# A change to a kernel

A Trainium2 kernel in raw Bass. Each change is traced through the code before it is run; then its result is given, and at the end why.

## The inputs

From the reference program:

~~~python
D_MODEL = 1024
BATCH = 1
SEQ = 256
DEPTH = 2
GRID_W = 64
N_MEM = 256
EPS = 1e-6
POOL_WIDTH = D_MODEL // 2
POOL_GROUPS = 4
POOL_GROUP_W = POOL_WIDTH // POOL_GROUPS
POOL_WINDOWS = (2, 4, 8, 16)
MLA_HEADS = 8
MLA_NOPE = 64
MLA_ROPE = 32
MLA_V = 64
MLA_QK = MLA_NOPE + MLA_ROPE
Q_LORA = D_MODEL // 4
KV_LORA = D_MODEL // 8
ROPE_THETA = 10000.0
Q_BLOCK = 128
W_IN_EVEN = POOL_WIDTH + Q_LORA + KV_LORA + MLA_ROPE
MIX_EVEN = POOL_WIDTH + MLA_HEADS * MLA_V
NA_HEADS = 16
NA_HEAD_DIM = 64
NA_KH = 8
NA_KW = 16
NA_WIDTH = NA_HEADS * NA_HEAD_DIM
MEM_HEADS = 4
MEM_HEAD_DIM = D_MODEL // MEM_HEADS
D_FF = 4 * D_MODEL
N_A = DEPTH // 2
N_B = DEPTH - N_A
D_FF_2 = 2816
D_RNN = 1280
N_GATE_BLOCKS = 5
GATE_BW = D_RNN // N_GATE_BLOCKS
CONV_WIDTH = 4
LRU_C = 8.0
N_HEADS = 16
HEAD_DIM = D_MODEL // N_HEADS
DILATION_PAIRS = ((128, 1), (512, 4), (2048, 16))
N_GROUPS = len(DILATION_PAIRS)
DEEPNORM_ALPHA = float((2 * DEPTH) ** 0.25)
LN_EPS = 1e-5
NEG_INF = -1e30
def setup_inputs(seed=0):
    out = dict(first_inputs(seed))
    for name, value in second_inputs(seed + 1).items():
        if name != "x":
            out[name + "_2"] = value
    return out
def setup_inputs(seed=0):
    import zlib
    import numpy as np
    out = dict(_drawn_inputs(seed))
    spreads = {}
    factors = {'mix_norm_g': 3.968,
     'xattn_norm_g': 8.0,
     'mem_q_g': 8.0,
     'mem_tok_norm_g': 8.0,
     'mem_k_g': 8.0,
     'pool_scale': 4.604,
     'q_lora_g': 8.0,
     'kv_lora_g': 8.0,
     'mla_q_g': 8.0,
     'mla_k_g': 8.0,
     'na_q_g': 8.0,
     'na_k_g': 8.0,
     'na_rpb': 5.233,
     'rg_conv_b_2': 5.529,
     'rg_gate_b_2': 45.699}
    for name, (base, spread) in spreads.items():
        noise = np.random.default_rng([zlib.crc32(name.encode()), seed]).standard_normal(out[name].shape)
        drawn = base * np.exp(spread * noise) if base else spread * noise
        out[name] = __import__('jax').numpy.asarray(drawn.astype(out[name].dtype))
    for name, factor in factors.items():
        out[name] = (out[name] * factor).astype(out[name].dtype)
    return out
~~~

## The kernel

This version passes the check below. Parts that the changes do not touch are left out, as marked.

~~~python
from contextlib import ExitStack
import numpy as np
import concourse.bass as bass
from concourse import mybir
F32 = mybir.dt.float32
F32R = mybir.dt.float32r
ALU = mybir.AluOpType
ACT = mybir.ActivationFunctionType
AX = mybir.AxisListType
P = 128
S = 256
D = 1024
# ... lines 13 to 16 left out
NA_HEADS = 16
# ... lines 18 to 33 left out
RING = 4
# ... lines 35 to 41 left out
for _l in (0, 1):
    if _l == 1:
        STREAM += [("na_q", 8, 1024, 8), ("na_k", 8, 1024, 8), ("na_v", 8, 1024, 4), ("out_o", 8, 1024, 8)]
# ... lines 45 to 66 left out
UNIT0 = starts(STREAM)
ACC0 = starts(STREAM, 3)
UNITS = {row[0]: row[1] for row in STREAM}
CHUNKS = {row[0]: row[3] for row in STREAM}
# ... lines 71 to 97 left out
CCOL = starts(CONSTS := [("ident", 128), ("ones", 128), ("pick2", 30), ("pick1", 15), ("rot", 96), ("namask", 64),
                         ("cos", 256), ("sin", 256)])
NCONST = sum(n for _, n in CONSTS)
class Pos:
    def __init__(self, base, i=0, per=0):
        self.base, self.i, self.per = base, i, per
    def __call__(self, k=0):
        if isinstance(self.i, int):
            return self.base + k + self.i * self.per
        return self.i * self.per + (self.base + k)
    def shift(self, k):
        return Pos(self.base + k, self.i, self.per)
    def slot(self):
        return self.base % RING
    def laps(self):
        return Pos(self.base // RING + 1, self.i, self.per // RING)()
# ... lines 114 to 128 left out
def build(nc, dram, out):
    ctx = ExitStack()
    with ctx:
# ... lines 132 to 145 left out
        big = sb("big", [P, 40, S])
# ... lines 147 to 151 left out
        def chunks(t, k, n):
            return t[:, k:k + n, :].rearrange("p k s -> p (k s)")
# ... lines 154 to 376 left out
        def _(sp):
# ... lines 378 to 390 left out
            for name, n, width, _ in STREAM:
                size = 4 if n % 4 == 0 and name != "dq" else n
                for k, i in turns(sp, n, size, first=1):
                    for j in range(size):
                        u = Pos(UNIT0[name] + k + j, i, size)
                        if u.base < 2:
                            continue
                        if u.base >= RING:
                            sp.wait_ge(lo_split, u(1 - RING))
                        if name == "rg":
                            kind, nth = RG_ORDER[k + j]
                            source = dram["rg_" + kind][nth, :, :]
                        elif name == "dq":
                            source = dram[name][query_chunk(k + j), :, :]
                        elif name == "kv_v2":
                            source = dram["kv_v"][4 + k + j, :, :]
                        else:
                            source = dram[name][Pos(k + j, i, size)(), :, :]
                        sp.dma_start(raw[:, u.slot(), 0:width], source).then_inc(raw_landed[u.slot()], 16)
                        if name == "na_q" and k + j == 0:
                            at = CCOL["namask"]
                            for r in range(GRID_H):
                                sp.dma_start(na_mask[32 * r:32 * r + 32].rearrange("p (t c) -> p t c", t=2),
                                             dram["consts"][0:GRID_W, at:at + GRID_W].rearrange("(t p) c -> p t c", t=2)
                                             ).then_inc(mask_landed, 16)
                        if name == "na_k" and k + j < 7:
                            heads = [k + j]
                        elif name == "out_o" and k + j >= 4:
                            heads = {4: (7,), 5: (8, 9), 6: range(10, NA_HEADS)}.get(k + j, ())
                        else:
                            heads = []
                        for h in heads:
                            if h >= 4:
                                sp.wait_ge(bias_masked, h - 3)
                            for r in range(GRID_H):
                                at = (GRID_H - 1 - r) * GRID_W
                                sp.dma_start(na_stage[h % 4][32 * r:32 * r + 32].rearrange("p (t k) -> p t k", t=2),
                                             dram["rpb"][h, :, at:at + S].rearrange("(t p) k -> p t k", t=2)
                                             ).then_inc(bias_landed[h % 4], 16)
                        if u.base == RING:
                            sp.dma_start(con[:, :], dram["consts"]).then_inc(consts_loaded, 16)
                        if u.base == RING + 4:
                            sp.dma_start(par[:, few:], dram["params"][:, few:]).then_inc(more_loaded, 16)
                            sp.dma_start(chunks(x, 0, 8), dram["x"]).then_inc(more_loaded, 16)
            for m in range(DC):
                sp.wait_ge(ln_out, 5 * DC + m + 1)
                sp.dma_start(out[:, m, :], x[:, m, :]).then_inc(stored, 16)
            sp.wait_ge(stored, 16 * DC)
        @block_.tensor
        def _(pe):
            def three(o, lhs_hi, lhs_lo, rhs_hi, rhs_lo, start, stop):
                nc.tensor.matmul(o, lhs_hi, rhs_hi, start=start, stop=False)
                nc.tensor.matmul(o, lhs_hi, rhs_lo, start=False, stop=False)
                return nc.tensor.matmul(o, lhs_lo, rhs_hi, start=False, stop=stop)
            def by_high(b, lhs_hi, both, start):
                nc.tensor.matmul(pt[:, b, :], lhs_hi, both.rearrange("p t s -> p (t s)"), start=start, stop=False)
            def by_low(b, lhs_lo, both, stop):
                return nc.tensor.matmul(pt[:, b, 0:S], lhs_lo, both[:, 0, :], start=False, stop=stop)
            def abreast(name, wait_src, kq, wide, last, begin=0, bank0=0, both=None, src=None):
                pe.wait_ge(*wait_src(kq))
                w = slice(kq * P, kq * P + P)
                if both is not None:
                    for j in range(begin, wide):
# ... lines 454 to 456 left out
                        by_high(bank0 + j, w_hi[:, u % RING, w], both, kq == 0)
                for j in range(begin, wide):
# ... lines 459 to 463 left out
                    if both is not None:
                        mm = by_low(bank0 + j, w_lo[:, u % RING, w], both, last)
                    else:
                        mm = three(pt[:, bank0 + j, 0:S], w_hi[:, u % RING, w], w_lo[:, u % RING, w],
# ... lines 468 to 486 left out
            def project(name, kc, src, wait_src=None, after=None, each=None, first_k=0, pending=0,
                        follows=False, wide=2, whole=False, high=None, shift=None, begun=0, bank0=0):
                u0, m0, m_n = UNIT0[name], ACC0[name], CHUNKS[name]
                upm = 2 if kc > 11 else 1
                nb = 4
                kpu = kc // upm
# ... lines 493 to 499 left out
                if upm == 1 and wait_src:
# ... lines 501 to 504 left out
                    for kq in range(1 if high else begun, kc):
                        abreast(name, wait_src, kq, wide, kq == kc - 1, bank0=bank0, both=both_of(0, kq),
# ... lines 507 to 513 left out
                for k, i in turns(pe, m_n, size, first=1, last=1):
                    for j in range(size):
# ... lines 516 to 518 left out
                        b = bank0 + (k + j) % nb
                        if k + j >= nb or follows:
                            pe.wait_ge(acc_free, m(1 - nb))
                        for h in range(upm):
                            u = Pos(u0 + (k + j) * upm + h, i, size * upm)
# ... lines 524 to 552 left out
            def project_tokens(name, within=None, bank0=0, src=None):
                u0, halves = UNIT0[name], CHUNKS[name] // 2
                high, low = src or ins
                for n in range(halves):
                    pe.wait_ge(acc_free, ACC0[name] + 2 * n - 2)
                    for q in range(4):
                        u = u0 + 4 * n + q
                        pe.wait_ge(lo_split, u + 1)
                        for kk in range(2):
                            k = 2 * q + kk
                            w = slice(kk * 512, kk * 512 + 512)
                            for t in range(2):
                                ts = slice(t * P, t * P + P)
                                o = pt[:, bank0 + 2 * n + t, :]
# ... lines 567 to 588 left out
            def vec_sum_of(name, c):
                pe.wait_ge(vec_sq, VEC0[name] + c + 1)
                sq = y[:, c % 8, :]
                if c < 8:
                    h, heads = ((2 * c, con[:, CCOL["pick2"] + 14:CCOL["pick2"] + 16]) if name == "na"
# ... lines 594 to 598 left out
                    for t in range(2):
                        for k, part in enumerate(parts):
                            mm = nc.tensor.matmul(pt[:, 7, HEADS * t + h:HEADS * t + h + n],
                                                  part[:, t * P:t * P + P], heads,
# ... lines 603 to 629 left out
            def attend(name, heads, score, turn, value, first=None):
                h0 = HEAD0[name]
                for s in range(heads + 3):
                    if first:
                        first(s)
                    if s < heads:
# ... lines 636 to 638 left out
                    if 2 <= s < heads + 2:
# ... lines 640 to 881 left out
            def na_scores(p):
                if p == 0:
                    pe.wait_ge(vec_normed, PAIR0["na"] + 2)
                if p == 1:
                    pe.wait_ge(acc_free, ACC0["na_v"] + 2)
# ... lines 887 to 916 left out
            def out_o_abreast(k):
                if k == 0:
                    pe.wait_ge(biased, NA_HEADS - 2)
                abreast("out_o", from_act("na"), k, 2, False, bank0=4, both=act_both[:, k])
            project_tokens("na_v", within=in_values)
            pe.wait_ge(pads_zeroed, 1)
            na_scores(2)
            for p in range(PAIRS):
                na_turn(2 * p)
                if p == 0:
                    pe.wait_ge(acc_free, ACC0["na_v"] + 4)
# ... lines 928 to 930 left out
                for k in {4: (0,), 5: (1, 2), 6: (3, 4), 7: (5,)}.get(p, ()):
# ... lines 932 to 934 left out
            project("out_o", 8, acts, from_act("na"), begun=7, bank0=4)
# ... lines 936 to 978 left out
            def later_values(first, last):
                for i in range(first, last):
# ... lines 981 to 985 left out
                    tokens = (in_lo if part == 1 else in_hi)[:, k, t * P:t * P + P]
                    mm = nc.tensor.matmul(pt[:, t, :], tokens, weight, start=(k == 0 and part == 0),
# ... lines 988 to 1034 left out
            project_tokens("kv_v", bank0=4)
# ... lines 1036 to 1123 left out
            dil_value(6)
            pe.wait_ge(max_ready, h0 + HEADS)
            for k in range(3):
                do_abreast(k)
            dil_turn(14)
            do_abreast(3)
            dil_turn(15)
            do_abreast(4)
            dil_value(7)
            do_abreast(5)
            do_abreast(6)
            into_layer_norm("do", 8, from_act("dil"), 4, first_k=DC, wide=3, begun=7)
            swiglu(1, 1, "ln4", 5)
        @block_.scalar
        def _(act):
            links = [0]
            def link(ins):
                links[0] += 1
                ins.then_inc(act_step, 1)
                act.wait_ge(act_step, links[0])
            def split(u):
                if u.base >= TOTAL:
                    return
                w = slice(0, WIDTH[u.base])
                act.wait_ge(raw_landed[u.slot()], 16 * u.laps() if isinstance(u.i, int) else u.laps() * 16)
# ... lines 1149 to 1155 stand in the diff
                    for j in range(size):
# ... lines 1157 to 1163 stand in the diff
            def mix_high(k):
                nc.scalar.activation(act_hi[:, MIX0_AT + k, :], x[:, k, :], ACT.Copy,
                                     scale=gain("mix0", k)).then_inc(in_hi_ready, 1)
            def mem_high(n):
                act.wait_ge(mem_landed[n], 16)
                for k in (2 * n, 2 * n + 1):
                    nc.scalar.activation(in_hi[:, k, :], spare[:, k, :], ACT.Copy,
                                         scale=gain("mt", k)).then_inc(in_hi_ready, 1)
            def half_units(part):
                w = slice(512 * part, 512 * part + 512)
                for u in range(2):
                    act.wait_ge(raw_landed[u] if part else half_landed[u], 16)
                    nc.scalar.activation(w_hi[:, u, w], raw[:, u, w], ACT.Copy
                                         ).then_inc(hi_split if part else half_high, 1)
            def mem_squares(n):
                for k in (2 * n, 2 * n + 1):
                    nc.scalar.activation(y[:, k, :], spare[:, k, :], ACT.Square).then_inc(mem_squared, 1)
            def next_input(name):
                def go(m):
                    k = m.base
                    act.wait_ge(acc_free, ACC0[PRODUCER[name]] + k + 1)
                    nc.scalar.activation(in_hi[:, k, :], x[:, k, :], ACT.Copy,
                                         scale=1.0 if name == "b2" else gain(name, k)).then_inc(in_hi_ready, 1)
                return go
            def rms_root(name):
# ... lines 1189 to 1214 left out
            def vec_roots(name, width, rows=0):
                act.wait_ge(vec_sum, VEC0[name] + (16 if rows else 8))
                if rows:
                    act.wait_ge(heads_wide_ready, 2)
                    nc.scalar.activation(all_rstd[0:rows], pt[0:rows, 6, 0:S], ACT.Sqrt, bias=eps[0:rows],
                                         scale=1.0 / width)
                h = MEM_HEADS if rows == 0 else rows
                nc.scalar.activation(q_rstd[:, :, 0:h],
                                     pt[:, 7, 0:2 * HEADS].rearrange("p (t h) -> p t h", t=2)[:, :, 0:h],
                                     ACT.Sqrt, bias=eps, scale=1.0 / width).then_inc(vec_root, 1)
            def attend(name, heads, exps, width, out_of):
                h0 = HEAD0[name]
                for s in range(1, heads + 4):
                    if s <= heads:
# ... lines 1229 to 1238 left out
                    if 2 <= s < heads + 2:
# ... lines 1240 to 1243 left out
                        nc.scalar.activation(probs_t(h)[:, 0:width], pt[:, 6, 0:width], ACT.Copy
                                             ).then_inc(turned_copied, 1)
            def exps_plain(h):
                for t in range(2):
                    e = nc.scalar.activation(probs(h)[:, t * S:t * S + S], pt[:, h % 4, t * S:t * S + S], ACT.Exp,
                                             scale=q_rstd[:, t, h:h + 1], bias=nmax[h % 2][:, t:t + 1], accum_out=esum[h % 2][:, t:t + 1])
                return e
            def na_exps(h):
                act.wait_ge(max_ready, HEAD0["na"] + h + 1)
                if h >= 4:
                    act.wait_ge(probs_turned, HEAD0["na"] + h - 3)
                for t in range(2):
                    sums_t = na_sums[h % 4][:, t * NA_KEYS:t * NA_KEYS + NA_KEYS]
                    e = nc.scalar.activation(na_window(h, t), sums_t.rearrange("p (r c) -> p r c", r=GRID_H), ACT.Exp,
                                             bias=na_nmax[h % 4][:, t:t + 1], accum_out=na_esum[h % 4][:, t:t + 1])
                e.then_inc(exp_ready, 1)
            def na_copy(h):
                act.wait_ge(probs_turned, HEAD0["na"] + h + 1)
                act.wait_ge(heads_out, HEAD0["na"] + h // 2 * 2)
                nc.scalar.activation(na_probs_t(h), pt[:, NA_TURN_BANK[h % 2], :], ACT.Copy).then_inc(turned_copied, 1)
            def na_high(p):
                act.wait_ge(heads_out, HEAD0["na"] + 2 * p + 2)
                nc.scalar.activation(grid_rows(act_hi[:, p, :]), na_out(p), ACT.Copy).then_inc(act_hi_ready, 1)
            def na_attend():
                na_exps(2)
                na_exps(3)
                for p in range(PAIRS):
                    na_copy(2 * p)
# ... lines 1272 to 1277 stand in the diff
                na_high(PAIRS - 1)
                split(Pos(UNIT0["na_v"] + 7 + RING))
            def dil_exps(h):
                v = dil_sums[h % 3]
                act.wait_ge(max_ready, HEAD0["dil"] + h + 1)
                for t, r in ((0, slice(0, P)), (1, slice(P, TRI))):
                    e = nc.scalar.activation(v[:, :, r], v[:, :, r], ACT.Exp, scale=-1.0, bias=dil_nmax[h % 4][:, t:t + 1],
                                             accum_out=dil_esum[h % 8][:, t:t + 1])
                e.then_inc(exp_ready, 1)
            def dil_copy(h):
                act.wait_ge(probs_turned, HEAD0["dil"] + h + 1)
                act.wait_ge(heads_out, HEAD0["dil"] + h // 2)
                nc.scalar.activation(dil_probs_t(h), pt[:, 6, 0:TRI], ACT.Copy).then_inc(turned_copied, 1)
            def query_half(n):
                act.wait_ge(unit_used, UNIT0["dq"] + n + 1)
                nc.scalar.activation(big[:, query_chunk(n), :], pt[:, query_bank(n), S:2 * S], ACT.Copy
                                     ).then_inc(half_copied, 1)
            def after_query(n):
                split(Pos(UNIT0["dq"] + n + RING))
            def dil_spread(p):
                act.wait_ge(heads_out, HEAD0["dil"] + p + 1)
                nc.scalar.activation(big[:, 8 + p, :], pt[:, 7, S:2 * S], ACT.Copy).then_inc(dil_wide, 1)
            def dil_high(p):
                act.wait_ge(dil_scaled, p + 1)
                nc.scalar.activation(act_hi[:, DC + p, :], big[:, p, :], ACT.Copy).then_inc(act_hi_ready, 1)
            def dil_attend():
# ... lines 1304 to 1350 left out
            split(Pos(2))
            mem_squares(1)
            mem_squares(2)
            split(Pos(3))
            mem_squares(3)
            units("mem_k", after=lambda m: rms_root("mt") if m.base == 4 else None)
# ... lines 1357 to 1365 left out
            units("mem_v", after=in_mem_v, hold=True)
            split(Pos(UNIT0["mem_v"] + 7 + RING))
# ... lines 1368 to 1370 left out
            units("in_t")
# ... lines 1372 to 1386 left out
            units("in_pool", after=latents)
# ... lines 1388 to 1453 left out
            split(Pos(UNIT0["uq"] + RING))
# ... lines 1455 to 1466 left out
            split(Pos(UNIT0["uq"] + RING + 1))
# ... lines 1468 to 1470 left out
            split(Pos(UNIT0["uq"] + RING + 2))
            mla_high(3)
            units("out_e", after=next_input("xa0"))
# ... lines 1474 to 1486 left out
            def memory_attention(l):
                units(f"mq{l}", after=queries_after(f"mq{l}", f"xa{l}", gained=True))
# ... lines 1489 to 1491 left out
                units(f"mo{l}", after=next_input(f"ff{l}"))
            def mlp(l):
                for h in range(2):
# ... lines 1495 to 1510 left out
                    else:
                        units(name, before=relu_half, after=relu_hi)
                    units(f"ff2_{l}{h}", upm=2, after=next_input(("mix1", "b2")[l]) if h == 1 else None)
            def first_units(name, before, after, middle):
                n, u0 = UNITS[name], UNIT0[name]
                for j in range(4):
                    split(Pos(u0 + j + RING))
                    if j == 0:
                        act.wait_ge(unit_used, u0 + 2)
                        before(Pos(0))
                        before(Pos(1))
                        middle()
                    if j == 2:
                        for m in range(2):
                            after(Pos(m))
                            act.wait_ge(unit_used, u0 + m + 3)
                            before(Pos(m + 2))
                after(Pos(2))
                after(Pos(3))
                for k, i in turns(act, n - 4, 4, last=1):
                    for j in range(4):
                        act.wait_ge(unit_used, Pos(u0 + 4 + k + j, i, 4)(1))
                        before(Pos(4 + k + j, i, 4))
                        split(Pos(u0 + 4 + k + j + RING, i, 4))
                        after(Pos(4 + k + j, i, 4))
            memory_attention(0)
            mlp(0)
            def keys_after(m):
                c = m.base + DC - 1
                act.wait_ge(acc_free, ACC0["na_q"] + c + 1)
                vec_square("na", c, 0)
            def values_after(m):
                if m.base == 0:
                    keys_after(Pos(DC))
                if m.base == 2:
                    vec_roots("na", 64, HEADS)
                if m.base == 4:
                    nc.scalar.activation(warm, eps, ACT.Exp)
                if m.base == 5:
                    na_exps(0)
                    na_exps(1)
            def half_of(name):
                def go(m):
                    if m.base >= 2:
                        act.wait_ge(acc_free, ACC0[name] + m.base - 1)
                    nc.scalar.activation(act_c[m.base % 2], pt[:, m.base % 4, S:2 * S], ACT.Copy
                                         ).then_inc(other_half, 1)
# ... lines 1558 to 1564 stand in the diff
                nc.scalar.activation(chunks(big, 16, 8)[:, 1024 * t + 512:1024 * t + 1024], pt[:, 2 + t, :], ACT.Copy,
                                     scale=rcol[:, t:t + 1]).then_inc(acc_free, 1)
            na_attend()
            units("out_o", after=next_input("xa1"))
            memory_attention(1)
            mlp(1)
            def ln_squares(n):
                def square(k):
                    nc.scalar.activation(spare[:, k, :], y[:, k, :], ACT.Square).then_inc(lnsq_ready, 1)
                def after(m):
                    if m.base == 0:
                        nc.scalar.activation(warm, eps, ACT.Sqrt)
                    if m.base == FIRST_MEAN:
                        for k in range(FIRST_MEAN + 1):
                            act.wait_ge(centred, (FIRST_MEAN + 1) * n + k + 1)
                            square(k)
                    if m.base > FIRST_MEAN:
                        act.wait_ge(acc_free, LN_ACC[n] + m.base + 1)
                        square(m.base)
                return after
            def layer_norm(n, held, last=False):
                act.wait_ge(var_done, n + 1)
                nc.scalar.activation(ln_rs, ln_var, ACT.Sqrt, bias=lneps).then_inc(ln_root, 1)
                act.wait_ge(rest_wide, n + 1)
                nc.scalar.activation(ln_rest_wide, pt[:, 7, 0:S], ACT.Copy).then_inc(rest_copied, 1)
                def shift(out, k):
                    return nc.scalar.activation(out[:, k, :], y[:, k, :], ACT.Identity, bias=gain("lnb", n * DC + k))
                for k in range(DC):
# ... lines 1593 to 1597 left out
                    if k == (1 if n == 3 else 5):
                        split(Pos(held))
                if n == 3:
                    split(Pos(held + 1))
                    split(Pos(held + 2))
# ... lines 1603 to 1605 left out
            def swiglu(l, f, n):
# ... lines 1607 to 1623 left out
                units(f"fi{l}{f}", before=half, after=after)
                units(f"fo{l}{f}", upm=2, after=ln_squares(n), hold=True)
# ... lines 1626 to 1664 left out
            for n, (kind, i) in enumerate(RG_ORDER):
# ... lines 1666 to 1676 left out
                split(Pos(u + RING))
# ... lines 1678 to 1683 left out
                if kind == "y" and i >= 3:
                    for k in {3: (0, 1), 4: (2, 3), 5: (4, 5)}.get(i, (i,)):
# ... lines 1686 to 1688 left out
            units("rg_out", after=ln_squares(1), hold=True)
# ... lines 1690 to 1692 left out
                nc.scalar.activation(big[:, 24 + m.base, :], pt[:, m.base % 4, S:2 * S], ACT.Copy,
                                     scale=k_scales[:, m.base:m.base + 1]).then_inc(other_half, 1)
            units("kv_k", before=key_half)
            units("kv_v")
            swiglu(1, 0, 3)
            act.wait_ge(ln_root, 4)
            act.dma_start(chunks(spare, 0, 8)[:, 0:3 * TRI], dram["dist"]).then_inc(dist_landed, 16)
            for q in (2, 3):
                split(Pos(UNIT0["kv_v2"] + q + RING))
            dil_attend()
            units("do", after=ln_squares(4), hold=True)
            layer_norm(4, UNIT0["do"] + 7 + RING)
            swiglu(1, 1, 5)
        @block_.vector
        def _(dve):
            v = nc.vector
            links = [0]
            def link(ins):
                links[0] += 1
                ins.then_inc(dve_step, 1)
                dve.wait_ge(dve_step, links[0])
            def split(u):
                if u.base >= TOTAL:
                    return
                w = slice(0, WIDTH[u.base])
# ... lines 1718 to 1724 stand in the diff
                    for j in range(size):
                        m = Pos((k + j) // upm, i, size // upm)
                        ends = j % upm == upm - 1
# ... lines 1728 to 1734 stand in the diff
                                dve.wait_ge(unit_used, Pos(u0 + k + j, i, size)(1))
                            after(m)
            def input_low(name, src):
                def go(m):
                    k = m.base
                    dve.wait_ge(in_hi_ready, IN0[name] + k + 1)
                    hi = in_hi[:, k, :].bitcast(F32)
                    if name != "b2":
                        e = v.scalar_tensor_tensor(out=in_lo[:, k, :], in0=src[:, k, :], scalar=gain(name, k),
                                                   in1=hi, op0=ALU.mult, op1=ALU.subtract)
                    else:
                        e = v.tensor_tensor(in_lo[:, k, :], src[:, k, :], hi, ALU.subtract)
                    e.then_inc(in_ready, 1)
                return go
            def mix_low(k):
                dve.wait_ge(in_hi_ready, IN0["mix0"] + k + 1)
                v.scalar_tensor_tensor(out=act_lo[:, MIX0_AT + k, :], in0=x[:, k, :], scalar=gain("mix0", k),
                                       in1=act_hi[:, MIX0_AT + k, :].bitcast(F32), op0=ALU.mult, op1=ALU.subtract
                                       ).then_inc(in_ready, 1)
            def rms_reciprocal(name):
                n = RMS.index(name)
                dve.wait_ge(root_ready, n + 1)
                v.reciprocal(rstd, root).then_inc(rstd_ready, 1)
                dve.wait_ge(rstd_ready, n + 1)
            def scaled_to(t, at, name, base=0):
                def go(m):
                    if m.base == 0 and name:
                        rms_reciprocal(name)
                    v.tensor_tensor(t[:, Pos(at + m.base, m.i, m.per)(), :], pt[:, m.base % 4, 0:S], rstd,
                                    ALU.mult).then_inc(acc_free, 1)
                return go
            def add_to_x(bank0=0):
                def go(m):
                    b = bank0 + m.base % 4
                    if m.base < DC - 1:
                        link(v.tensor_tensor(x[:, m(), :], x[:, m(), :], pt[:, b, S:2 * S], ALU.add))
                    v.tensor_tensor(x[:, m(), :], x[:, m(), :], pt[:, b, 0:S], ALU.add
                                    ).then_inc(acc_free, 1)
                return go
            def columns(name, nth):
                dve.wait_ge(cols_ready, nth)
                link(v.tensor_copy(rcol, pt[:, 5, 0:2 * P].rearrange("p (t c) -> p t c", t=2)[:, :, 0]))
            def vec_reciprocal(name, rows=0):
                dve.wait_ge(vec_root, ONCE[name])
                q = q_rstd[:, :, 0:rows if rows else MEM_HEADS]
                e = v.reciprocal(q, q)
                if rows:
                    e = v.reciprocal(all_rstd[0:rows], all_rstd[0:rows])
                e.then_inc(vec_rstd, 1)
                dve.wait_ge(vec_rstd, ONCE[name])
            def norm_pair(i, at, bank, factor):
                dve.wait_ge(spread, PAIR0["na"] + i + 1)
# ... lines 1787 to 1797 stand in the diff
                    if n >= by_dve:
                        continue
                    dve.wait_ge(unit_used, u0 + 4 * n + 4)
                    for t in range(2):
                        at = t * width + n * 512
                        if scaled:
                            e = v.tensor_scalar(dest[:, at:at + 512], pt[:, 2 * n + t, :], rcol[:, t:t + 1], None,
                                                ALU.mult)
                        else:
                            e = v.tensor_copy(dest[:, at:at + 512], pt[:, bank0 + 2 * n + t, :])
                        e.then_inc(acc_free, 1)
            def mem_k_norms(q):
                g = q - 1
                if 0 <= g < MEM_HEADS:
                    dve.wait_ge(hroot_ready, g + 1)
                    r = hroot[g % 2][:, 0:S]
                    link(v.reciprocal(r, r))
                    for c in range(2):
                        o = big[:, 24 + 2 * g + c, :]
                        e = v.scalar_tensor_tensor(out=o, in0=o, scalar=gain("mk", c), in1=r,
                                                   op0=ALU.mult, op1=ALU.mult)
                    e.then_inc(head_normed, 1)
            def attend(name, heads, maxes, norms, out_of, first=None):
                h0 = HEAD0[name]
                for s in range(heads + 4):
                    if first:
                        first(s)
                    if 2 <= s < heads + 2:
# ... lines 1826 to 1829 left out
                    if s < heads:
# ... lines 1831 to 1854 left out
                e.then_inc(biased, 1)
                dve.wait_ge(biased, h + 1)
                v.tensor_reduce(na_nmax[h % 4], na_sums[h % 4].rearrange("p (t k) -> p t k", t=2), AX.X, ALU.max,
                                negate=True).then_inc(max_ready, 1)
            def na_norms(h):
                dve.wait_ge(exp_ready, HEAD0["na"] + h + 1)
                v.reciprocal(na_esum[h % 4], na_esum[h % 4]).then_inc(na_inverse, 1)
                if h % 2:
                    return
                dve.wait_ge(na_inverse, h + 1)
                for t in range(2):
                    pr = na_window(h, t)
                    e = v.tensor_scalar(pr, pr, na_esum[h % 4][:, t:t + 1], None, ALU.mult)
                e.then_inc(even_normed, 1)
            def na_low(p):
                dve.wait_ge(act_hi_ready, ACT0["na"] + p + 1)
                v.tensor_tensor(grid_rows(act_lo[:, p, :]), na_out(p), grid_rows(act_hi[:, p, :]).bitcast(F32),
                                ALU.subtract).then_inc(act_ready, 1)
            def na_attend():
                for p in range(-1, PAIRS):
                    if p + 1 < PAIRS:
                        na_norms(2 * p + 2)
                        na_norms(2 * p + 3)
                    if p + 3 < PAIRS:
                        na_maxes(2 * p + 6)
# ... lines 1880 to 1885 stand in the diff
                dve.wait_ge(half_copied, HALF0["dq"] + n + 1)
                q = big[:, query_chunk(n), :]
                v.tensor_tensor(q, pt[:, query_bank(n), 0:S], q, ALU.add).then_inc(acc_free, 1)
            def after_query(n):
                split(Pos(UNIT0["dq"] + n + RING))
            def dil_min(h, groups, cols, scores, start, to):
                return v.tensor_tensor_reduce(out=dil_sums[h % 3][:, groups, cols], in0=scores, in1=dist[:, groups, cols],
                                              scale=-float(2.0 ** (-8.0 * (h + 1) / HEADS)), scalar=start,
                                              op0=ALU.add, op1=ALU.min, accum_out=to)
            def dil_first(h):
                dve.wait_ge(scores_first, h + 1)
                if h >= 3:
                    dve.wait_ge(group_sum, h - 2)
                dil_min(h, slice(0, 3), slice(0, P), pt[:, h % 2, 0:TRI].rearrange("p (g k) -> p g k", g=3), -NEG,
                        dil_nmax[h % 4][:, 0:1]).then_inc(max_first, 1)
            def dil_near(h):
                dve.wait_ge(scores_near, h + 1)
                dil_min(h, slice(0, 2), slice(P, TRI), pt[:, 2 + h % 2, :].rearrange("p (g k) -> p g k", g=2), -NEG,
                        dil_near_min[h % 4]).then_inc(max_near, 1)
            def dil_far(h):
                dve.wait_ge(scores_far, h + 1)
                dve.wait_ge(max_near, h + 1)
                dil_min(h, slice(2, 3), slice(P, TRI), pt[:, h % 2, 0:S].rearrange("p (g k) -> p g k", g=1),
                        dil_near_min[h % 4], dil_nmax[h % 4][:, 1:2]).then_inc(max_ready, 1)
            def dil_reciprocal(h):
# ... lines 1911 to 1920 left out
            def dil_attend():
                split(Pos(UNIT0["kv_v2"] + RING))
                split(Pos(UNIT0["kv_v2"] + RING + 1))
# ... lines 1924 to 1926 left out
                split(Pos(UNIT0["kv_v2"] + RING + 2))
                split(Pos(UNIT0["kv_v2"] + RING + 3))
# ... lines 1929 to 1932 left out
                for p in range(PAIRS - 1):
                    heads = (2 * p, 2 * p + 1)
                    query(3 * p + 3)
                    for h in heads:
                        dil_first(h)
                    for h in heads:
# ... lines 1939 to 1941 left out
                    for h in heads:
# ... lines 1943 to 1948 left out
                    for h in heads:
# ... lines 1950 to 1989 left out
            for u in range(2, RING):
                split(Pos(u))
# ... lines 1992 to 2026 left out
            units("mem_k", after=mem_k_after)
# ... lines 2028 to 2030 left out
            tokens("mem_v", mem_v, 1024, after_split=mem_k_norms, by_dve=1, hold=True)
            for k in range(DC):
                mix_low(k)
            split(Pos(UNIT0["mem_v"] + 7 + RING))
# ... lines 2035 to 2055 left out
            units("in_t", after=in_after)
# ... lines 2057 to 2086 left out
            tokens("in_pool", chunks(big, 0, 4), 512, after_split=latents, hold=True)
# ... lines 2088 to 2097 left out
            split(Pos(UNIT0["in_pool"] + 3 + RING))
# ... lines 2099 to 2163 left out
            split(Pos(UNIT0["uq"] + RING))
# ... lines 2165 to 2172 left out
            split(Pos(UNIT0["uq"] + RING + 1))
            mla_low(2)
            split(Pos(UNIT0["uq"] + RING + 2))
            mla_low(3)
            units("out_e", before=add_to_x(), after=input_low("xa0", x))
            def out_mem(h):
                return pt[:, 7 - 2 * (h % 2), :].rearrange("p (n s) -> p n s", n=2), act_hi[:, 2 * h:2 * h + 2, :], act_lo[:, 2 * h:2 * h + 2, :]
            def memory_attention(l):
                units(f"mq{l}", after=scaled_to(big, 0, f"xa{l}"))
                vec_reciprocal(f"mq{l}")
                attend(f"mem{l}", MEM_HEADS, maxes_plain, norms_full, out_mem)
                units(f"mo{l}", before=add_to_x(), after=input_low(f"ff{l}", x))
            def mlp(l):
                for h in range(2):
# ... lines 2187 to 2199 left out
                    if h == 0:
                        name = f"ff1_{l}{h}"
                        u0 = UNIT0[name]
                        for m in range(4):
                            if m % 2 == 0:
                                for j in (0, 1) if m == 0 else (2,):
                                    split(Pos(u0 + j + RING))
                            dve.wait_ge(unit_used, u0 + m + 1)
                            relu(Pos(m))
                        split(Pos(u0 + 3 + RING))
                        for k, i in turns(dve, UNITS[name] - 4, 4, last=1):
                            for j in range(4):
                                dve.wait_ge(unit_used, Pos(u0 + 4 + k + j, i, 4)(1))
                                relu(Pos(4 + k + j, i, 4))
                                split(Pos(u0 + 4 + k + j + RING, i, 4))
                    else:
                        units(f"ff1_{l}{h}", before=relu)
                    units(f"ff2_{l}{h}", upm=2, before=add_to_x(),
# ... lines 2218 to 2233 left out
            units("na_q", after=na_queries)
            def na_k_after(m):
                t = both_halves("na_k", m)
                v.tensor_tensor(big[:, 8 + m.base, :], t, rstd, ALU.mult).then_inc(acc_free, 1)
                if m.base == 0:
                    gains_scaled()
                if m.base == 1:
                    softplus_begun()
                if m.base == 2:
                    softplus_series((17, 15, 13, 11))
                if m.base == 3:
                    softplus_series((9, 7, 5, 3))
                if m.base == 4:
                    decays()
            units("na_k", after=na_k_after)
            columns("mix1", 3)
            dve.wait_ge(const_ready, 3)
            def after_values(q):
                if q == 2:
                    vec_reciprocal("na", HEADS)
                if q == 4:
                    for i in range(2):
                        norm_pair(i, 8, 4 + i, gain("nak"))
                if q == 5:
                    for i in range(2, 4):
                        norm_pair(i, 8, 4 + i, gain("nak"))
                    na_maxes(0)
# ... lines 2261 to 2267 stand in the diff
            mlp(1)
            def into_y(n):
                def go(m):
                    b = m.base
                    o = pt[:, b % 4, 0:S]
                    if b == 0 and n:
                        dve.wait_ge(ln_out, DC * n)
                    if b <= FIRST_MEAN:
                        e = v.scalar_tensor_tensor(out=y[:, b, :], in0=x[:, b, :], scalar=ALPHA, in1=o,
                                                   op0=ALU.mult, op1=ALU.add)
                    else:
                        e = v.tensor_tensor(y[:, b, :], y[:, b, :], o, ALU.add)
                    if b < DC - 1:
                        link(e)
                        e = v.tensor_tensor(y[:, b, :], y[:, b, :], pt[:, b % 4, S:2 * S], ALU.add)
                    e.then_inc(acc_free, 1)
                    if b == FIRST_MEAN:
                        dve.wait_ge(mean_ready, n + 1)
                        link(v.tensor_scalar(ln_shift, pt[:, 4, 0:S], -1.0 / (FIRST_MEAN * P), None, ALU.mult))
                        dve.wait_ge(acc_free, LN_ACC[n] + b + 1)
                        for k in range(b + 1):
                            v.tensor_tensor(y[:, k, :], y[:, k, :], ln_shift, ALU.add).then_inc(centred, 1)
                        for k in range(b + 1, DC):
                            e = v.scalar_tensor_tensor(out=y[:, k, :], in0=x[:, k, :], scalar=ALPHA, in1=ln_shift,
                                                       op0=ALU.mult, op1=ALU.add)
# ... lines 2293 to 2307 left out
            def layer_norm(n, held, last=False):
# ... lines 2309 to 2325 left out
                for k in range(DC + behind):
# ... lines 2327 to 2338 left out
                    if k == 4 and n == 3:
                        split(Pos(held))
                if n != 3:
                    split(Pos(held))
            def swiglu(l, f, n):
# ... lines 2344 to 2347 left out
                def halves(m):
# ... lines 2349 to 2357 left out
                units(name, before=halves)
                units(f"fo{l}{f}", upm=2, before=into_y(n), hold=True)
# ... lines 2360 to 2409 left out
            for n, (kind, i) in enumerate(RG_ORDER):
# ... lines 2411 to 2414 left out
                split(Pos(UNIT0["rg"] + n + RING))
# ... lines 2416 to 2428 left out
            units("rg_out", before=into_y_centred(1), hold=True)
# ... lines 2430 to 2436 left out
            units("kv_k", after=dil_keys)
            tokens("kv_v", chunks(big, 32, 8), 1024, scaled=False, bank0=4)
# ... lines 2439 to 2444 left out
            split(Pos(UNIT0["do"] + RING))
            for m in range(3, DC):
                dve.wait_ge(unit_used, UNIT0["do"] + m + 1)
                into_y_of_do(Pos(m))
                for k in (1, 2) if m == 3 else (m - 1,):
                    split(Pos(UNIT0["do"] + k + RING))
# ... lines 2451 to 2453 left out
        def _(pool):
# ... lines 2455 to 2507 left out
            for h in range(NA_HEADS):
# ... lines 2509 to 2529 left out
            for h in range(NA_HEADS - 5, NA_HEADS, 2):
# ... lines 2531 to 2640 left out
def windows(rpb):
    out = np.zeros((NA_HEADS, GRID_W, 2 * GRID_H - 1, GRID_W), np.float32)
# ... lines 2643 to 2647 left out
    return out.reshape(NA_HEADS, GRID_W, -1)
def pack(i):
# ... lines 2650 to 2662 left out
    w["na_q"], w["na_k"], w["na_v"] = stationary(qkv[:, :D]), stationary(qkv[:, D:2 * D]), moving(qkv[:, 2 * D:])
# ... lines 2664 to 2705 left out
~~~

## The check

Each version is built for the chip and then run in the instruction-level simulator with its race detector on. The run must end, and the outputs must be finite and agree with the reference within bounds. A version can fail by a data race, a semaphore race, a deadlock, NaN or inf, wrong values, a read of memory that it has not written, or a refusal by the build. The simulator fills memory that was never written with NaN and refuses most reads of bytes that still belong to an earlier tile.

## Change 1, to the kernel above

~~~diff
--- before.py
+++ after.py
@@ -1149,7 +1149,7 @@
                 if u.base >= RING:
                     act.wait_ge(unit_used, u(1 - RING))
                 nc.scalar.activation(w_hi[:, u.slot(), w], raw[:, u.slot(), w], ACT.Copy).then_inc(hi_split, 1)
-            def units(name, upm=1, before=None, after=None, hold=False):
+            def units(name, upm=1, before=None, after=None, hold=0):
                 n = UNITS[name]
                 size = 4 * upm if n % 4 == 0 and name not in OTHER0 else n
                 for k, i in turns(act, n, size, last=1):
@@ -1157,7 +1157,7 @@
                         if before:
                             act.wait_ge(unit_used, Pos(UNIT0[name] + k + j, i, size)(1))
                             before(Pos(k + j, i, size))
-                        if not (hold and k + j == n - 1):
+                        if not k + j >= n - hold:
                             split(Pos(UNIT0[name] + k + j + RING, i, size))
                         if after and j % upm == upm - 1:
                             after(Pos((k + j) // upm, i, size // upm))
@@ -1272,6 +1272,8 @@
                     na_copy(2 * p + 1)
                     if p >= 1:
                         na_high(p - 1)
+                    if p == 6:
+                        split(Pos(UNIT0["na_v"] + 6 + RING))
                     if p + 2 < PAIRS:
                         na_exps(2 * p + 4)
                         na_exps(2 * p + 5)
@@ -1558,7 +1560,7 @@
                 return go
             units("na_q", before=half_of("na_q"), after=queries_after("na_q", "mix1"))
             units("na_k", before=half_of("na_k"), after=keys_after)
-            units("na_v", after=values_after, hold=True)
+            units("na_v", after=values_after, hold=2)
             act.wait_ge(unit_used, UNIT0["na_v"] + 8)
             act.wait_ge(acc_free, ACC0["na_v"] + 2)
             for t in range(2):
@@ -1718,7 +1720,7 @@
                 dve.wait_ge(hi_split, u(1))
                 v.tensor_tensor(w_lo[:, u.slot(), w], raw[:, u.slot(), w], w_hi[:, u.slot(), w].bitcast(F32),
                                 ALU.subtract).then_inc(lo_split, 1)
-            def units(name, upm=1, before=None, after=None, hold=False):
+            def units(name, upm=1, before=None, after=None, hold=0):
                 n, u0 = UNITS[name], UNIT0[name]
                 size = 4 * upm if n % 4 == 0 and name not in OTHER0 else n
                 for k, i in turns(dve, n, size, last=1):
@@ -1728,7 +1730,7 @@
                         if before and ends:
                             dve.wait_ge(unit_used, Pos(u0 + k + j, i, size)(1))
                             before(m)
-                        if not (hold and k + j == n - 1):
+                        if not k + j >= n - hold:
                             split(Pos(u0 + k + j + RING, i, size))
                         if after and ends:
                             if not before:
@@ -1787,11 +1789,11 @@
                 o = chunks(big, at + 2 * i, 2)
                 v.scalar_tensor_tensor(out=o, in0=o, scalar=factor, in1=pt[:, bank, :], op0=ALU.mult, op1=ALU.mult
                                        ).then_inc(vec_normed, 1)
-            def tokens(name, dest, width, scaled=True, after_split=None, by_dve=2, hold=False, bank0=0):
+            def tokens(name, dest, width, scaled=True, after_split=None, by_dve=2, hold=0, bank0=0):
                 u0, halves = UNIT0[name], CHUNKS[name] // 2
                 for n in range(halves):
                     for q in range(4):
-                        if not (hold and 4 * n + q == 4 * halves - 1):
+                        if not 4 * n + q >= 4 * halves - hold:
                             split(Pos(u0 + 4 * n + q + RING))
                         if after_split:
                             after_split(4 * n + q)
@@ -1880,6 +1882,8 @@
                         na_maxes(2 * p + 7)
                     if p >= 1:
                         na_low(p - 1)
+                    if p == 6:
+                        split(Pos(UNIT0["na_v"] + 6 + RING))
                 na_low(PAIRS - 1)
                 split(Pos(UNIT0["na_v"] + 7 + RING))
             def query(n):
@@ -2261,7 +2265,7 @@
                     na_maxes(1)
                     na_maxes(2)
                     na_maxes(3)
-            tokens("na_v", chunks(big, 16, 8), 1024, after_split=after_values, by_dve=1, hold=True)
+            tokens("na_v", chunks(big, 16, 8), 1024, after_split=after_values, by_dve=1, hold=2)
             na_attend()
             units("out_o", before=add_to_x(4), after=input_low("xa1", x))
             memory_attention(1)
~~~

### Trace

1. Hunks in diff order.
 - ACT `units`: `hold` becomes a count. The test becomes `if not k + j >= n - hold`. It governs `split`, and so `w_hi`, `hi_split`, `raw_landed` and `unit_used`.
 - ACT `na_attend`: a new `split(Pos(UNIT0["na_v"] + 6 + RING))` at `p == 6`, before `na_exps(2 * p + 4)`.
 - ACT `units("na_v", ..., hold=2)`.
 - DVE `units`: the same test change. It touches `w_lo` and `lo_split`.
 - DVE `tokens`: the same count test, against `4 * halves - hold`.
 - DVE `na_attend`: a new split at `p == 6`, after `na_low(p - 1)`.
 - DVE `tokens("na_v", ..., hold=2)`.

2. Does the changed meaning of `hold` disturb the other callers? Calls such as `units("mem_v", after=in_mem_v, hold=True)` still pass True. `n - True` is n - 1, so `k + j >= n - 1` holds only for the last unit, as before. With `hold=0` the test `k + j >= n` is never met and every split is made. In `tokens`, True gives `4 * halves - 1`, the same single unit. Here `k + j` is a Python int; in a register loop `k` is the base, and the last turn is peeled by `last=1`, as the old equality test already needed. These callers keep their behaviour.

3. Which units move? `STREAM` lists `("na_v", 8, 1024, 4)` and then `("out_o", 8, 1024, 8)`, so UNIT0["out_o"] = UNIT0["na_v"] + 8. Write O for UNIT0["out_o"]. In the na_v phase, trip q splits na_v + q + 4:
 - q = 0 to 3 split na_v 4 to 7.
 - q = 4 splits O+0 and q = 5 splits O+1.
 - q = 6 would split O+2 and q = 7 would split O+3.

 With `hold=2`, trips 6 and 7 are skipped. O+2 moves to `p == 6` in `na_attend`, and O+3 stays at its end. `halves` is 4 // 2 = 2, so `4 * halves - 2` is 6 and DVE agrees with ACT. Each unit is still split exactly once and in order on both engines, so the `hi_split` and `lo_split` counts still name the right units.

4. Does the tensor engine need O+2 before it is split? `out_o_abreast(k)` calls `abreast("out_o", ..., k, 2, ...)`, with `wide` 2, and its j runs over 0 and 1. Those are chunks O+0 and O+1, with one unit per chunk. Both are split at q = 4 and q = 5, before `na_attend`. O+2 is first needed in `project("out_o", ..., begun=7, bank0=4)`, after all the pairs. On this path the delay costs nothing.

5. Is the slot free for the moved split? ACT does `act.wait_ge(unit_used, u(1 - RING))`, which for O+2 is na_v + 7, meaning na_v unit 6 has been used. `project_tokens("na_v", ...)` comes before the attention on the tensor queue, so that wait is met. The raw data for O+2 is loaded after `sp.wait_ge(lo_split, u(1 - RING))` with u = O+2, which is O-1. This is the split of O-2 (na_v 6), done at q = 2. The new split's own inputs are available.

6. Who else waits for `lo_split` to count O+2? The SP queue does, through the same line. For u = O+4 the value is O+1; for O+5 it is O+2; for O+6 it is O+3. The last value is reached only once DVE has finished the split of O+2. SP is one program and stops at the wait, so everything written after it is stopped too.

7. What follows that wait on SP? In the `out_o` branch, `{4: (7,), 5: (8, 9), 6: range(10, NA_HEADS)}` gives the attention bias loads tied to each unit. Heads 0 to 6 are issued with na_k units 0 to 6, head 7 with O+4, and heads 8 and 9 with O+5. Heads 10 to 15 come with O+6, after the wait for `lo_split` >= O+3. These DMAs fill `na_stage[h % 4]` and increment `bias_landed[h % 4]`. No other printed line loads a bias for head 10.

8. When does DVE need head 10? DVE's `na_attend` runs p from -1 to PAIRS - 1, where 16 heads make PAIRS 8. Inside the loop, `if p + 3 < PAIRS` leads to `na_maxes(2 * p + 6)` and `na_maxes(2 * p + 7)`:
 - p = -1 takes heads 4 and 5.
 - p = 0 takes heads 6 and 7.
 - p = 1 takes heads 8 and 9.
 - p = 2 takes heads 10 and 11.
 - p = 4 takes heads 14 and 15, the last.

 The split of O+2 is at p = 6, four trips after the first need and after every `na_maxes` of the loop.

9. Does `na_maxes(10)` really wait for that load? Its opening lines are left out. The printed end increments `biased`, waits `dve.wait_ge(biased, h + 1)` and reduces `na_sums[h % 4]` into `na_nmax`, so the biased scores are formed there. SP's `sp.wait_ge(bias_masked, h - 3)` shows that each staged bias is masked per head before its buffer is reloaded. The sums for head 10 can be right only if they wait for head 10's landed and masked bias. Without such a wait the unmodified kernel would race, yet it passes the race detector. So DVE stops at p = 2 in `na_maxes(10)`.

10. Can anything break the cycle? From `na_attend` on, `lo_split` is incremented only in DVE's `split`. DVE's next split in program order is the one at `p == 6`, behind the blocked trip. ACT's split of O+2 would give only `hi_split`. ACT itself stops at its p = 3, where `na_exps(2 * p + 4)` is `na_exps(10)` and waits for `max_ready` of head 10, which DVE has not given. The tensor engine then lacks the exponentials for that head. In the old version O+2 was split at q = 6 of `tokens("na_v", ...)`, before `na_attend`, so SP could run ahead.

11. Remaining check: the held O+3 split stays after the loop. SP needs it only for O+7 (`lo_split` >= O+4), which carries no heads because `.get(k + j, ())` is empty for 7. The old hold of one was therefore harmless, and the second held unit is the one that carries bias loads.

12. Weighing. The cycle is DVE at `na_maxes(10)` → bias of head 10 → SP at the load of O+6 → `lo_split` O+3 → DVE's split at `p == 6`. It holds on every schedule, since each link is program order on one queue or a semaphore count. No earlier fault was found. The only unseen link is the exact bias wait inside `na_maxes`. The forecast is that the run stops with instructions waiting on each other.

Verdict before the run: it deadlocks (chance of passing: 3 in 100).

### Result

The version deadlocked.

~~~text
DeadlockException: Deadlock detected!
simulate(): machine quiescent with 5 timeline(s) still parked — deadlock:
  Core 0: PE waits for PL, PL waits for SP, SP waits for DVE, DVE waits for PE.
  The program has branches, so an instruction said to be still to come may never run.
  Core 0: PE is stuck at I-4512 (EventSemaphore, just before kernel.py:904): odd_normed (Sem174) is 2 and must be >= 3. PL I-18641 (TensorScalarPtr, kernel.py:2509) would add 1, but comes 4 instructions after I-18636, where PL is stuck; 5 more instructions would add to it.
  Core 0: PL is stuck at I-18636 (EventSemaphore, just before kernel.py:2530): bias_landed2 (Sem118) is 128 and must be >= 192. SP I-501 (DMACopy, kernel.py:427) would add 16, but comes 1 instruction after I-499, where SP is stuck; 7 more instructions would add to it.
  Core 0: SP is stuck at I-499 (DMACopy, kernel.py:409): lo_split (Sem125) is 141 and must be >= 142. DVE I-16062 (TensorTensor, kernel.py:1721) would add 1, but comes 45 instructions after I-15988, where DVE is stuck; 250 more instructions would add to it.
  Core 0: DVE is stuck at I-15988 (EventSemaphore, just before kernel.py:1854): scores_ready (Sem171) is 22 and must be >= 23. PE I-4520 (Matmult, kernel.py:894) would add 1, but comes 7 instructions after I-4512, where PE is stuck; 9 more instructions would add to it.
  ... the rest is left out
~~~

## Trying a fix

Steps 10 and 12 found this cycle: SP needs `lo_split` 142 for O+6; PL needs `bias_landed2` 192, head 10's load; PE needs `odd_normed` 3; DVE needs `scores_ready` 23 before its split. Issuing heads 10 to 15 with O+5 frees them while keeping the split at `p == 6`.

~~~diff
--- before.py
+++ after.py
@@ -417,5 +417,5 @@
                             heads = [k + j]
                         elif name == "out_o" and k + j >= 4:
-                            heads = {4: (7,), 5: (8, 9), 6: range(10, NA_HEADS)}.get(k + j, ())
+                            heads = {4: (7,), 5: range(8, NA_HEADS)}.get(k + j, ())
                         else:
                             heads = []
~~~

O+5 needs only the split of O+1, made before `na_attend`. Heads 10 to 15 then wait on `bias_masked` alone, which still guards each reuse of `na_stage`. Their order and their counts stay. SP now loads O+6 after head 15's bias and the split at `p == 6`; the tensor engine needs O+6 only in the final `project`. The remaining risk is a left-out wait in the attention that needs O+6 or O+2 earlier, which looks unlikely. Chance of passing: 92 in 100.

The patched version passed the check.

The run confirms that issuing heads 10 to 15 behind O+5 removes the deadlock, with the split kept at `p == 6`; it was not run on a chip. "Steps 10 and 12 found this cycle" goes too far: neither step has the Pool link through `odd_normed` or DVE's wait for `scores_ready`. The patch gives up loading O+6 before the biases of heads 10 to 15. Splitting O+2 at `p == 1` on both engines would likely serve too, but is untried.

## Why change 1 failed

The rule, from the code and the message, is that a queue stopped at a wait issues nothing behind it. Before the change, the split of O+2 at q = 6 of `tokens("na_v", ...)`, ahead of `na_attend`, let SP pass that wait. The Trainium skill's page "Debugging Trainium Hangs" lists an unsatisfiable set of semaphore waits as a cause of hangs, so a chip would hang too (not run).

The trace in hindsight. Steps 6 to 8 decided it.

Step 9 rested on the left-out opening of `na_maxes`. DVE's recorded wait is for `scores_ready` 23, not the bias; Pool waits for the bias.

Step 10, "The tensor engine then lacks the exponentials for that head": PE lacks `odd_normed` 3, likely head 5. Its "ACT itself stops at its p = 3" is likely p = 2, in `na_copy(5)`; ACT's wait is not printed.

Step 12, "The only unseen link is the exact bias wait": the links DVE to PE and PE to Pool were unseen too. The result settles the doubt that the cycle closes.

To carry over. When a step that frees a ring slot is moved later in one engine's program, find the load that waits for its count, list every other DMA behind that load on the same queue, and check that none feeds work which the moved step now follows.
